# A change to a kernel

A Trainium2 kernel in raw Bass. Each change is traced through the code before it is run; then its result is given, and at the end why.

## The inputs

From the reference program:

~~~python
D_MODEL = 1024
BATCH = 1
SEQ = 512
DEPTH = 2
DEC_BATCH = 8
DEC_SEQ = 16
PAST_LEN = 128
CHUNK = 64
GROUP_W = D_MODEL // 4
HEAD_DIM = 64
N_HEADS_G = GROUP_W // HEAD_DIM
POOL_WINDOWS = (2, 4, 8, 16)
POOL_GW = GROUP_W // len(POOL_WINDOWS)
POOL_STATE = max(POOL_WINDOWS) - 1
CONV_W = 3
RWKV_DECAY_RANK = 32
RWKV_A_RANK = 32
RWKV_GATE_RANK = 64
RWKV_IN = 3 * GROUP_W + RWKV_DECAY_RANK + RWKV_A_RANK + RWKV_GATE_RANK
RWKV_SPLITS = (GROUP_W, 2 * GROUP_W, 3 * GROUP_W, 3 * GROUP_W + RWKV_DECAY_RANK,
               3 * GROUP_W + RWKV_DECAY_RANK + RWKV_A_RANK)
POOL_IN = GROUP_W
CONV_IN = 3 * GROUP_W
SB_IN = 3 * GROUP_W
PROJ_IN = POOL_IN + RWKV_IN + CONV_IN + SB_IN
PROJ_SPLITS = (POOL_IN, POOL_IN + RWKV_IN, POOL_IN + RWKV_IN + CONV_IN)
D_FF = 256 * ((8 * D_MODEL // 3 + 255) // 256)
Q_BLOCK = 128
RMS_EPS = 1e-6
GN_EPS = 64e-5
kernel_name = 'hybrid_stream_encoder_step'
_drawn_inputs = setup_inputs
def setup_inputs(seed: int = 0) -> dict:
    key = jax.random.key(seed)
    kk = jax.random.split(key, 32)
    L, D, G, H, N = DEPTH, D_MODEL, GROUP_W, N_HEADS_G, HEAD_DIM
    def nrm(i, shape, s):
        return jax.random.normal(kk[i], shape, jnp.float32) * s
    return {
        'x_prompt': nrm(0, (BATCH, SEQ, D), 1.0),
        'x_sample': nrm(1, (DEC_BATCH, DEC_SEQ, D), 1.0),
        'cache_sb_k': nrm(2, (L, DEC_BATCH, PAST_LEN, H, N), 1.0),
        'cache_sb_v': nrm(3, (L, DEC_BATCH, PAST_LEN, H, N), 1.0),
        'state_wkv': nrm(4, (L, DEC_BATCH, H, N, N), 0.5),
        'state_shift': nrm(5, (L, DEC_BATCH, RWKV_IN), 1.0),
        'state_conv': nrm(6, (L, DEC_BATCH, CONV_W - 1, G), 1.0),
        'state_pool': nrm(7, (L, DEC_BATCH, POOL_STATE, G), 1.0),
        'norm_g': 1.0 + nrm(8, (L, 6, D), 0.05),
        'ffn_w_gate': nrm(9, (L, 2, D, D_FF), D ** -0.5),
        'ffn_w_up': nrm(10, (L, 2, D, D_FF), D ** -0.5),
        'ffn_w_down': nrm(11, (L, 2, D_FF, D), D_FF ** -0.5),
        'w_in': nrm(12, (L, D, PROJ_IN), D ** -0.5),
        'w_out': nrm(13, (L, D, D), D ** -0.5),
        'pool_w': nrm(14, (L, len(POOL_WINDOWS), POOL_GW, POOL_GW), POOL_GW ** -0.5),
        'pool_scale': 1.0 + nrm(15, (L, G), 0.1),
        'rwkv_mu': jax.random.uniform(kk[16], (L, RWKV_IN), jnp.float32),
        'rwkv_w0': jax.random.uniform(kk[17], (L, G), jnp.float32, -6.0, -1.0),
        'rwkv_w2': nrm(18, (L, RWKV_DECAY_RANK, G), 0.1),
        'rwkv_a0': nrm(19, (L, G), 0.1),
        'rwkv_a2': nrm(20, (L, RWKV_A_RANK, G), 0.1),
        'rwkv_g2': nrm(21, (L, RWKV_GATE_RANK, G), RWKV_GATE_RANK ** -0.5),
        'rwkv_k_k': 1.0 + nrm(22, (L, G), 0.1),
        'rwkv_k_a': 1.0 + nrm(23, (L, G), 0.1),
        'rwkv_r_k': nrm(24, (L, H, N), 0.1),
        'rwkv_ln_w': 1.0 + nrm(25, (L, G), 0.05),
        'rwkv_ln_b': nrm(26, (L, G), 0.02),
        'conv_w': nrm(27, (L, CONV_W, G), CONV_W ** -0.5),
    }
def setup_inputs(seed=0):
    import zlib
    import numpy as np
    out = dict(_drawn_inputs(seed))
    spreads = {}
    factors = {'rwkv_ln_w': 3.159, 'rwkv_ln_b': 7.579}
    for name, (base, spread) in spreads.items():
        noise = np.random.default_rng([zlib.crc32(name.encode()), seed]).standard_normal(out[name].shape)
        drawn = base * np.exp(spread * noise) if base else spread * noise
        out[name] = __import__('jax').numpy.asarray(drawn.astype(out[name].dtype))
    for name, factor in factors.items():
        out[name] = (out[name] * factor).astype(out[name].dtype)
    return out
~~~

## The kernel

This version passes the check below. Parts that the changes do not touch are left out, as marked.

~~~python
import math
from contextlib import ExitStack
import concourse.bass as bass
from concourse import mybir
from concourse.alu_op_type import AluOpType as ALU
F32 = mybir.dt.float32
F32R = mybir.dt.float32r
ACT = mybir.ActivationFunctionType
P = 128
DEPTH, D, TP, NSTR, TS, PAST = 2, 1024, 512, 8, 16, 128
T = TP + NSTR * TS
TT = T // P
# ... lines 13 to 47 left out
NHALF = T // 2
KHALF = DC // 2
# ... lines 50 to 133 left out
def build(nc, io):
    es = ExitStack()
    with es:
        sems = {}
        def sem(name):
            name = STEP_OF[name][0] if name in STEP_OF else name
            if name not in sems:
                sems[name] = es.enter_context(nc.semaphore(name))
            return sems[name]
# ... lines 143 to 196 left out
        TS_ = sb("token_sums", [P, 3, KHALF, 2, NHALF], F32R, scope)
# ... lines 198 to 275 left out
        PS = es.enter_context(nc.psum_tensor("ps", [P, 8, 512], F32))
# ... lines 277 to 297 left out
        SECOND, FIRST, THIRD = range(3)
# ... lines 299 to 311 left out
        TBANKS = PS[:, 4:8, 0:NHALF]
# ... lines 313 to 512 left out
        def _(pool):
            def low(b, n=SLOTS, later=0):
                s, u = b % NSLOT, b // NSLOT
                pool.wait_ge(sem(f"hi_ready{s}"), u + 1 + later)
                nc.gpsimd.tensor_tensor(WLO[s][:, 0:n], RAW[s][:, 0:n], WHI[s][:, 0:n].bitcast(F32), ALU.subtract).then_inc(sem(f"lo_ready{s}"), 1)
# ... lines 518 to 531 left out
            def low_half(s, part):
                return nc.gpsimd.tensor_tensor(WLO[s][:, part], RAW[s][:, part], WHI[s][:, part].bitcast(F32), ALU.subtract)
            def sums_low(n, i, c):
# ... lines 535 to 540 left out
                nc.gpsimd.tensor_tensor(WLO[up][:], RAW[up][:], WHI[up][:].bitcast(F32), ALU.subtract).then_inc(sem(f"lo_ready{up}"), 1)
                pool.wait_ge(sem("fourth_high"), k)
                nc.gpsimd.tensor_tensor(XLO[:, X4], XRAW[:, X4], XHI[:, X4].bitcast(F32), ALU.subtract).then_inc(sem("fourth_low"), 1)
# ... lines 544 to 581 left out
        def _(act):
# ... lines 583 to 605 left out
                if i == 0:
                    act.wait_ge(sem("y_added"), adds_before(e + 1))
                else:
                    act.wait_ge(sem(f"late_added{g}"), late_count(e, i - 1))
                A(SCR[:, 0, GROUPS[g]], (YM if e % 3 == 1 else Y)[:, m, GROUPS[g]], ACT.Square).then_inc(sem(f"late_squares{g}"), 1)
            def last_squares(e, g):
                n = len(late_tiles(e))
                if g == 0:
                    act.wait_ge(sem("first_group"), first_groups(e, n))
                else:
                    after_use(tile_end(e, DC - 1))
                act.wait_ge(sem(f"late_added{g}"), late_count(e, n - 1))
                A(SCR[:, 0, GROUPS[g]], psetg(1, g), ACT.Square).then_inc(sem(f"y7_squares{g}"), 1)
            def last_copy(e):
                A((YM if e % 3 == 1 else Y)[:, DC - 1, GROUPS[1]], psetg(1, 1), ACT.Copy).then_inc(sem("y7_copied"), 1)
            def post_root(e, g):
                half = e % 3 != 1
                act.wait_ge(sem(f"norm_sums{g}"), 2 * e + 2)
                A(GCOLS[g], POST_SUMS[g], ACT.Sqrt, bias=EPSC[:, 1:2] if half else EPSC[:, 0:1], scale=(4.0 if half else 1.0) / D).then_inc(sem(f"norm_root{g}"), 1)
            def pre_root(p, g):
                act.wait_ge(sem(f"norm_sums{g}"), 2 * p + 1)
                A(GCOLS[g], PRE_SUMS[g], ACT.Sqrt, bias=EPSC[:, 0:1], scale=1.0 / D).then_inc(sem(f"norm_root{g}"), 1)
            def cross(p):
                e = p - 1
                if p:
                    late = late_tiles(e)
                    for i in range(len(late)):
                        late_squares(e, i, 0)
                        if i == 0 and p % 3 == 2:
                            round_weights(first_block(p))
                    last_squares(e, 0)
                    post_root(e, 0)
                    late_squares(e, 0, 1)
                if p == 3 * DEPTH:
                    last_squares(e, 1)
                    last_copy(e)
                    post_root(e, 1)
                    return
                b0 = first_block(p)
                if p % 3 != 2:
                    round_weights(b0)
                if p == 0:
                    round_weights(b0 + 1)
                    act.wait_ge(sem("vec_ready"), 1)
                if p == 3:
                    act.wait_ge(sem("vec_ready"), 2)
                rounds = {2: 1, 5: 2} if p else {1: 2}
                for k in range(DC):
                    x_high(p, 0, k)
                    if p and k == 1:
                        for i in range(1, len(late)):
                            late_squares(e, i, 1)
                    if p and k == 4:
                        last_squares(e, 1)
                        last_copy(e)
                    if k in rounds:
                        round_weights(b0 + rounds[k])
                for k in range(5):
                    x_square(p, 0, k)
                    if p and k == 1:
                        post_root(e, 1)
                round_weights(b0 + 3)
                for k in range(DC):
                    x_high(p, 1, k)
                    if k < 3:
                        x_square(p, 0, 5 + k)
                    x_square(p, 1, k)
                pre_root(p, 0)
                pre_root(p, 1)
            def y_square(e, m):
                act.wait_ge(sem("y_copied"), copies_before(e) + m + 1)
                if m >= 2:
                    act.wait_ge(sem("y_added"), adds_before(e) + m - 1)
                A(SGB if m else ACC[:], (YM if e % 3 == 1 else Y)[:, m, :], ACT.Square).then_inc(sem("y_squares"), 1)
            def silu(n, j):
                act.wait_ge(sem("gate_scaled"), n * FT + j + 1)
                A(SGB, SGB, ACT.Silu).then_inc(sem("silu"), 1)
            def base_second(n, l, f):
                act.wait_ge(sem("up_scaled"), n * FT + 2)
                for c in range(KHALF):
# ... lines 686 to 698 stand in the diff
                act.wait_ge(sem("gate_scaled"), i * 2 + (n * FT + c + 1))
                A(two_banks(c, A_), two_banks(c, A_), ACT.Silu).then_inc(sem("silu"), 1)
            def first_kept(n, i, c):
                act.wait_ge(sem("p1_in"), pair_count(n, i, c) + 1)
                A(P1S[:], bank(c, A_), ACT.Copy).then_inc(sem("p1_kept"), 1)
            def sums_high(n, i, c, first=False):
                k, (ug, uu) = pair_count(n, i, c) + 1, pair_blocks(n, i, c)
                gate, up = weight_slots(n, c)
                act.wait_ge(sem(f"raw_loaded{up}"), uu * 16)
                act.wait_ge(sem("up_scaled"), i * 2 + (n * FT + c - 1))
                A(weight_bank(c, B_), RAW[up][:, FRONT], ACT.Copy).then_inc(sem("a21_copied"), 1)
                act.wait_ge(sem(f"raw_loaded{gate}"), ug * 16)
                A(WHI[gate][:], RAW[gate][:], ACT.Copy).then_inc(sem(f"hi_ready{gate}"), 1)
                act.wait_ge(sem("third_weights"), k)
                A(WHI[up][:], RAW[up][:], ACT.Copy).then_inc(sem(f"hi_ready{up}"), 1)
                act.wait_ge(sem("second_weights"), k)
                if not first:
                    act.wait_ge(sem("p5_in"), k - 1)
                A(XHI[:, X1], weight_bank(c, B_), ACT.Copy).then_inc(sem("extra_highs"), 1)
                if not first:
                    act.wait_ge(sem("p6_in"), k - 1)
                A(XHI[:, X2], weight_bank(c, D_), ACT.Copy).then_inc(sem("extra_highs"), 1)
                act.wait_ge(sem("fourth_weights"), k)
                A(XHI[:, X4], XRAW[:, X4], ACT.Copy).then_inc(sem("fourth_high"), 1)
            def row_high(n, r):
                act.wait_ge(sem("hidden"), n * FT + r + 1)
                A(hidden_high(r), HU[:, r, :], ACT.Copy).then_inc(sem("hidden_hi"), 1)
            def ffn(l, f):
                n, b0, e, i0 = l * 2 + f, ffn_block(l, f), l * 3 + 2 * f, WINO_FROM // 2
                round_weights(b0 + 4)
                silu(n, 0)
                round_weights(b0 + 5)
                base_second(n, l, f)
                silu(n, 1)
                round_weights(b0 + 6)
                token_highs(n)
                round_weights(b0 + 7)
                silu(n, 2)
                sums_high(n, i0, 0, True)
                silu(n, 3)
                fourth_high(n, l, f)
                first_kept(n, i0, 0)
                sums_high(n, i0, 1)
                with act.Fori(i0, FT // 2 - 1) as i:
                    for c in (1, 2):
                        pair_silu(n, i, c - 1)
                        first_kept(n, i, c)
                        sums_high(n, i, c + 1)
                i, w = FT // 2 - 1, (n + 1) * WINO
                pair_silu(n, i, 0)
                first_kept(n, i, 1)
                act.wait_ge(sem("p6_in"), w)
                for r in range(4):
                    row_high(n, r)
                round_down(l, f, 0)
                act.wait_ge(sem("p5_in"), w)
                for r in range(4, 8):
                    row_high(n, r)
                round_down(l, f, 1)
                act.wait_ge(sem("p7_in"), w)
                for r in range(8, HI_TURNED):
                    row_high(n, r)
                pair_silu(n, i, 1)
                act.wait_ge(sem("p3_in"), w)
                for r in range(HI_TURNED, FT):
                    if r == 17:
                        round_down(l, f, 2)
                    row_high(n, r)
                for m in range(6):
                    for q in (range(3, 8), (8,))[m] if m < 2 else range(3 * m + 3, 3 * m + 6):
                        round_down(l, f, q)
                    y_square(e, m)
                for q in range(21, 24):
                    round_down(l, f, q)
            act.wait_ge(sem("zeroed"), 1)
            for l in range(DEPTH):
                for name, (r, n) in VEC.items():
                    src = io["norm_g" if name == "norm_g" else ("rwkv_" + name if name not in ("pool_scale", "conv_w") else name)][l]
                    if name in ("norm_g", "conv_w"):
                        src = src.rearrange("s (c p) -> s c p", p=P).rearrange("s c p -> (s c) p")
# ... lines 779 to 960 left out
        def _(dve):
# ... lines 962 to 984 left out
            def cross(p):
# ... lines 986 to 1012 left out
                    if ks[0] == 0:
                        dve.wait_ge(sem(f"norm_spread{g}"), 2 * e + 2)
                    if ks[0] == 0 and g == 1:
                        dve.wait_ge(sem("y7_copied"), p)
                    fence()
                    for n, k in enumerate(ks):
                        spread_y(g, k, n)
                    fence()
                    for n, k in enumerate(ks):
                        add_x(g, k, n)
                def h_low(g, k):
                    c = DC - 1 - k
                    dve.wait_ge(sem(f"h_hi{g}"), p * DC + k + 1)
                    V.scalar_tensor_tensor(out=H[:, c, 1, GROUPS[g]], in0=XT[:, c, GROUPS[g]], scalar=vec(l1, "norm_g", 2 * s1 * DC + c),
                                           in1=H[:, c, 0, GROUPS[g]].bitcast(F32), op0=ALU.mult, op1=ALU.subtract).then_inc(sem(f"h_ready{g}"), 1)
                def pre_rstd(g):
                    dve.wait_ge(sem(f"norm_root{g}"), 2 * p + 1)
                    diagonal(g).then_inc(sem(f"norm_diag{g}"), 1)
                def rstd_kept(g):
                    dve.wait_ge(sem(f"norm_spread{g}"), 2 * p + 1)
                    V.tensor_copy(ACC[:, GROUPS[g]].rearrange("p (i n) -> p i n", n=P), PRE_SPREAD[g])
                if p:
                    n = len(late_tiles(e))
                    for i in range(n):
                        late(i, 0)
                    dve.wait_ge(sem("y7_squares0"), e + 1)
                    V.tensor_copy(Yb[:, DC - 1, GROUPS[0]], psetg(1, 0))
                    post_rstd(0)
                    late(0, 1)
                if p == 3 * DEPTH:
                    for ks in ((0, 1), (2, 3), (4, 5), (6, 7)):
                        x_chunks(0, ks)
                    post_rstd(1)
                    dve.wait_ge(sem("norm_spread1"), 2 * e + 2)
                    dve.wait_ge(sem("y7_copied"), p)
                    for k in range(DC):
                        c = DC - 1 - k
                        V.scalar_tensor_tensor(out=Yb[:, c, GROUPS[1]], in0=Yb[:, c, GROUPS[1]], scalar=vec(l0, "norm_g", (2 * s0 + 1) * DC + c),
                                               in1=POST_SPREAD[1], op0=ALU.mult, op1=ALU.mult).then_inc(sem("last_terms"), 1)
                    dve.wait_ge(sem("rows_in"), TT)
                    for h, b in enumerate(ROW_BANKS[PT]):
                        V.tensor_copy(IO[:, PT, h * 512:(h + 1) * 512], PS[:, b, :])
                    fence().then_inc(sem("sample_rows"), 1)
                    return
                x_chunks(0, (0,))
                x_chunks(0, (1,))
                if p:
                    for i in range(1, n):
                        late(i, 1)
                for k in (2, 4, 6):
                    x_chunks(0, (k, k + 1))
                for k in range(3):
                    h_low(0, k)
                if p:
                    post_rstd(1)
                for k in (0, 2, 4, 6):
                    x_chunks(1, (k, k + 1))
                for k in range(3, DC):
                    h_low(0, k)
                for k in range(DC):
                    h_low(1, k)
                pre_rstd(0)
                pre_rstd(1)
                rstd_kept(0)
                rstd_kept(1)
                fence()
            def gate_up(n, b0, j):
                for k, (dst, name) in enumerate(((SGB, "gate_scaled"), (HB, "up_scaled"))):
                    after_use(b0 + 2 * j + k)
                    V.tensor_tensor(dst, pset(2 * (j % 2) + k), ACC[:], ALU.mult).then_inc(sem(name), 1)
                fence()
            def gated(n, j):
                dve.wait_ge(sem("silu"), n * FT + j + 1)
                V.tensor_tensor(HU[:, j, :], HB, SGB, ALU.mult)
                fence().then_inc(sem("hidden"), 1)
            def token_sums(n, l, f):
                g = [vec(l, "norm_g", 4 * f * DC + c) for c in range(DC)]
                dve.wait_ge(sem("token_base"), n + 1)
                for c in range(KHALF):
                    V.scalar_tensor_tensor(out=TURNED_RAW[:, FIRST, c, 1, :], in0=XT[:, c, EARLY], scalar=g[c], in1=TBANKS[:, c], op0=ALU.mult, op1=ALU.subtract)
# ... lines 1093 to 1109 stand in the diff
                fence().then_inc(sem("token_lows"), 1)
            def fourth_low(n):
                dve.wait_ge(sem("token_fourth_high"), n + 1)
                V.tensor_tensor(H[:, FRONT, 1, LATE], T4RAW[:], H[:, FRONT, 0, LATE].bitcast(F32), ALU.subtract)
                fence().then_inc(sem("token_fourth_low"), 1)
            def pair_gated(n, i, c):
                dve.wait_ge(sem("silu"), i * 2 + (n * FT + c + 1))
                V.tensor_tensor(by_half(HU[:, i * 2 + c, :]), two_banks(c, A_), by_half(HB), ALU.mult)
                fence().then_inc(sem("hidden"), 1)
            def weight_sums(n, i, c):
                k, (ug, uu) = pair_count(n, i, c) + 1, pair_blocks(n, i, c)
                gate, up = weight_slots(n, c)
                dve.wait_ge(sem("a21_copied"), k)
                dve.wait_ge(sem(f"raw_loaded{gate}"), ug * 16)
                V.tensor_tensor(RAW[up][:, FRONT], RAW[gate][:, FRONT], weight_bank(c, B_), ALU.subtract)
                fence()
                V.scalar_tensor_tensor(out=weight_bank(c, B_), in0=weight_bank(c, B_), scalar=-1.0, in1=RAW[up][:, REAR], op0=ALU.mult, op1=ALU.subtract)
                fence().then_inc(sem("third_weights"), 1)
                V.scalar_tensor_tensor(out=weight_bank(c, D_), in0=weight_bank(c, B_), scalar=-1.0, in1=RAW[gate][:, FRONT], op0=ALU.mult, op1=ALU.subtract)
                fence().then_inc(sem("second_weights"), 1)
            def extra_lows(n, i, c):
                k = pair_count(n, i, c) * 2
                for x, b in ((X1, B_), (X2, D_)):
                    dve.wait_ge(sem("extra_highs"), k + x + 1)
                    V.tensor_tensor(XLO[:, x], weight_bank(c, b), XHI[:, x].bitcast(F32), ALU.subtract).then_inc(sem("extra_lows"), 1)
            def fourth_weights(n, i, c):
                V.tensor_tensor(XRAW[:, X4], RAW[weight_slots(n, c)[0]][:, REAR], weight_bank(c, D_), ALU.subtract)
                fence().then_inc(sem("fourth_weights"), 1)
            def row_low(n, r):
                dve.wait_ge(sem("hidden_hi"), n * FT + r + 1)
                V.tensor_tensor(HLO[:, r, :], HU[:, r, :], hidden_high(r).bitcast(F32), ALU.subtract)
                fence().then_inc(sem("hidden_split"), 1)
            def row_lows(n, rows):
                for r in rows:
                    row_low(n, r)
            def second_sum(n, i, c):
                k = pair_count(n, i, c) + 1
                dve.wait_ge(sem("p6_in"), k)
                dve.wait_ge(sem("p1_kept"), k)
                V.tensor_tensor(U2S[:], bank(c, B_), P1S[:], ALU.add).then_inc(sem("u2_kept"), 1)
            def third_sum(n, i, c):
                k = pair_count(n, i, c) + 1
                dve.wait_ge(sem("p7_in"), k)
                V.tensor_tensor(U3S[:], bank(c, B_), P1S[:], ALU.add)
                fence()
                V.tensor_tensor(bank(c, B_), bank(c, C_), U3S[:], ALU.add).then_inc(sem("c22_made"), 1)
            def up_out(n, i, c):
                dve.wait_ge(sem(f"block_used{weight_slots(n, c)[1]}"), pair_blocks(n, i, c)[1])
                V.tensor_tensor(bank(c, D_), bank(c, D_), U3S[:], ALU.add)
                fence()
                V.tensor_tensor(by_half(HB), two_banks(c, D_), by_half(ACC[:]), ALU.mult)
                fence().then_inc(sem("up_scaled"), 1)
            def gate_sum(n, i, c):
                dve.wait_ge(sem("p3_in"), pair_count(n, i, c) + 1)
                V.tensor_tensor(bank(c, C_), bank(c, C_), U2S[:], ALU.add)
            def gate_out(n, i, c):
                fence()
                dve.wait_ge(sem(f"block_used{weight_slots(n, c)[0]}"), pair_blocks(n, i, c)[0])
                V.tensor_tensor(two_banks(c, A_), two_banks(c, A_), by_half(ACC[:]), ALU.mult)
                fence().then_inc(sem("gate_scaled"), 1)
            def pair_evac(n, i, c, first=False):
                second_sum(n, i, c)
                if first:
                    fourth_low(n)
                else:
                    pair_gated(n, i, c - 1)
                weight_sums(n, i, c + 1)
                third_sum(n, i, c)
                extra_lows(n, i, c + 1)
                up_out(n, i, c)
                gate_sum(n, i, c)
                fourth_weights(n, i, c + 1)
                gate_out(n, i, c)
            def ffn(l, f):
                n, b0, i0 = l * 2 + f, ffn_block(l, f), WINO_FROM // 2
                gate_up(n, b0, 0)
                gated(n, 0)
                gate_up(n, b0, 1)
                token_sums(n, l, f)
                gate_up(n, b0, 2)
                gated(n, 2)
# ... lines 1191 to 1194 left out
                gated(n, 3)
# ... lines 1196 to 1234 left out
            for l in range(DEPTH):
# ... lines 1236 to 1250 left out
                def token_shift(t):
                    c = W_RWKV[t] - GC
                    xp, xs = XS[:, c, 0:TP], XS[:, c, TP:T].rearrange("p (b t) -> p b t", b=NSTR)
                    V.tensor_tensor(xp, RWP[:, c, 0:TP], RWP[:, c, 1:1 + TP], ALU.subtract)
                    V.tensor_tensor(xs, RWS[:, c, :, 0:TS], RWS[:, c, :, 1:1 + TS], ALU.subtract)
# ... lines 1256 to 1300 left out
                V.tensor_tensor(CSP[:], CS[:], CSP[:], ALU.subtract)
# ... lines 1302 to 1363 left out
                for g in range(GC):
# ... lines 1365 to 1373 left out
                    for e in range(2):
                        pr = slice(64 * e, 64 * e + 64)
                        sp_, ss_ = bufs[e]
                        V.scalar_tensor_tensor(out=DIF[pr, g, 0:TP], in0=sp_[pr, POOL_ST:], scalar=IW[pr, g:g + 1], in1=PBP[pr, g, POOL_ST:], op0=ALU.mult, op1=ALU.subtract)
                        V.scalar_tensor_tensor(out=DIF[pr, g, TP:T].rearrange("p (b t) -> p b t", b=NSTR), in0=ss_[pr, :, POOL_ST:], scalar=IW[pr, g:g + 1], in1=PBS[pr, g, :, POOL_ST:], op0=ALU.mult, op1=ALU.subtract)
# ... lines 1379 to 1383 left out
                    V.tensor_tensor(DIF[:, g, 0:16], DIF[:, g, 0:16], PBP[:, g, POOL_ST:POOL_ST + 16], ALU.subtract)
# ... lines 1385 to 1426 left out
                for u in range(UNITS):
# ... lines 1428 to 1439 left out
                    if u == UNITS - 5:
                        dve.wait_ge(sem("conv_hi"), nth(l, "conv_hi"))
                        V.tensor_tensor(H[:, 4:6, 1, :], CV[:, 4:6, :], H[:, 4:6, 0, :].bitcast(F32), ALU.subtract)
                    if u == UNITS - 2:
                        dve.wait_ge(sem("pool_hi"), nth(l, "pool_hi"))
                        V.tensor_tensor(H[:, 0:2, 1, :], CV[:, 2:4, :], H[:, 0:2, 0, :].bitcast(F32), ALU.subtract)
# ... lines 1446 to 1448 left out
                V.tensor_tensor(attn_rows(1, 1), PROMPT_OUT[1], attn_rows(1, 0).bitcast(F32), ALU.subtract)
# ... lines 1450 to 1453 left out
                V.tensor_tensor(H[:, 6:8, 1, TP:T], SAMPLE_OUT, H[:, 6:8, 0, TP:T].bitcast(F32), ALU.subtract)
                dve.wait_ge(sem("attn_hi"), nth(l, "attn_hi"))
                V.tensor_tensor(attn_rows(0, 1), PROMPT_OUT[0], attn_rows(0, 0).bitcast(F32), ALU.subtract)
                fence().then_inc(sem("attn_split"), 1)
                dve.wait_ge(sem("masks_loaded"), (l + 1) * 16)
                def intra(p, k, within):
                    lanes = PAIRS[p]
                    if k < len(lanes):
# ... lines 1462 to 1474 left out
                        V.tensor_tensor(X[:, a], every_head(EYE), X[:, a], ALU.subtract)
                        fence().then_inc(sem(f"inv_ready{a}"), 1)
                        V.tensor_tensor(XTR[:, slot], every_head(EYE), XTR[:, slot], ALU.subtract).then_inc(sem(f"xt_ready{a}"), 1)
# ... lines 1478 to 1494 left out
                    for a, t in lanes:
                        if v + 1 < LEVELS[p]:
                            dve.wait_ge(sem(f"x_update_in{a}"), lane_count(l, p, a, PROMPT_LEVELS - 1, SAMPLE_LEVELS - 1) + v + 1)
                            V.tensor_tensor(X[:, a].rearrange("p j n -> p (j n)"), X[:, a].rearrange("p j n -> p (j n)"), PS[:, 4 + 2 * a, G:2 * G], ALU.subtract).then_inc(sem(f"inv_ready{a}"), 1)
                        dve.wait_ge(sem(f"xt_update_in{a}"), lane_count(l, p, a, PROMPT_LEVELS, SAMPLE_LEVELS) + v + 1)
                        xt = XTR[:, t % 4].rearrange("p j n -> p (j n)")
                        V.tensor_tensor(xt, xt, PS[:, 5 + 2 * a, 0:G], ALU.subtract).then_inc(sem(f"xt_ready{a}"), 1)
# ... lines 1502 to 1569 left out
                for ts, done in zip(PARTS, ("yr_hi", "sample_yr_hi")):
                    dve.wait_ge(sem(done), nth(l, done))
                    V.tensor_tensor(H[:, 2:4, 1, ts], SCR[:, :, ts], H[:, 2:4, 0, ts].bitcast(F32), ALU.subtract)
# ... lines 1573 to 1578 left out
        def _(pe):
# ... lines 1580 to 1599 left out
            def token_sums(out, g, bufs):
# ... lines 1601 to 1604 left out
            def post_sums(e, g):
                pe.wait_ge(sem(f"y7_squares{g}"), e + 1)
                token_sums(POST_SUMS[g], g, (ACC, SGB)).then_inc(sem(f"norm_sums{g}"), 1)
# ... lines 1608 to 1610 left out
            def pre_sums(p, g):
                pe.wait_ge(sem(f"squares_summed{g}"), (p + 1) * (DC - 1))
                token_sums(PRE_SUMS[g], g, (ACC,)).then_inc(sem(f"norm_sums{g}"), 1)
# ... lines 1614 to 1694 left out
            def summed_pair(n, i, c):
# ... lines 1696 to 1702 left out
                half_product(bank(c, B_), XHI[:, X2], XLO[:, X2], TS_[:, SECOND]).then_inc(sem("p6_in"), 1)
                half_product(bank(c, C_), XHI[:, X1], XLO[:, X1], TS_[:, FIRST]).then_inc(sem("p5_in"), 1)
                pe.wait_ge(sem(f"lo_ready{up}"), uu)
                pe.wait_ge(sem("u2_kept"), k)
                half_product(bank(c, B_), WHI[up][:, FRONT], WLO[up][:, FRONT], TS_[:, THIRD], first=False).then_inc(sem("p7_in"), 1)
# ... lines 1708 to 1716 left out
            def ffn(l, f):
                n, e, b0 = l * 2 + f, l * 3 + 2 * f, ffn_block(l, f)
                for j in range(2, WINO_FROM):
                    pe.wait_ge(sem("gate_scaled"), n * FT + j - 1)
                    pe.wait_ge(sem("up_scaled"), n * FT + j - 1)
                    if j == 3:
                        pe.wait_ge(sem("token_banks_read"), n + 1)
# ... lines 1724 to 2309 left out
~~~

## The check

Each version is built for the chip and then run in the instruction-level simulator with its race detector on. The run must end, and the outputs must be finite and agree with the reference within bounds. A version can fail by a data race, a semaphore race, a deadlock, NaN or inf, wrong values, a read of memory that it has not written, or a refusal by the build. The simulator fills memory that was never written with NaN and refuses most reads of bytes that still belong to an earlier tile. The race detector takes semaphore waits and drains, with what follows from them, as order. Queue order serves between TensorE's matmuls and transposes, except in the row-tile case below; on another engine it does not order a compute instruction's write after an earlier compute instruction's read, whatever the distance. It also counts as data races, when nothing orders them, two engines on one PSUM bank and 32-partition quadrant, reads included; two matmuls from different row tiles of one tiling mode into one bank and quadrant; and two Pool instructions in which different Q7 cores both read or both write the same 16 partitions, the cores being counted from each operand's start partition. A wait on an engine's compute instruction covers its earlier compute instructions. Most reads of SBUF or PSUM bytes last written under another tensor's name are refused, padding included.

## Change 1, to the kernel above

~~~diff
--- before.py
+++ after.py
@@ -686,13 +686,14 @@
                     end = A(TBANKS[:, c], XT[:, c, LATE], ACT.Copy, scale=vec(l, "norm_g", 4 * f * DC + c))
                 end.then_inc(sem("token_base"), 1)
             def token_highs(n):
-                act.wait_ge(sem("token_sums"), 3 * n + 1)
+                act.wait_ge(sem("token_sums"), 4 * n + 1)
                 A(TS_[:, FIRST, :, 0, :], TURNED_RAW[:, FIRST, :, 1, :], ACT.Copy).then_inc(sem("token_highs"), 1)
-                act.wait_ge(sem("token_sums"), 3 * n + 2)
+                act.wait_ge(sem("token_sums"), 4 * n + 2)
                 A(TS_[:, THIRD, :, 0, :], TBANKS, ACT.Copy).then_inc(sem("token_highs"), 1)
+                act.wait_ge(sem("token_sums"), 4 * n + 3)
                 A(TS_[:, SECOND, :, 0, :], TURNED_RAW[:, SECOND, :, 1, :], ACT.Copy).then_inc(sem("token_highs"), 1)
             def fourth_high(n, l, f):
-                act.wait_ge(sem("token_sums"), 3 * n + 3)
+                act.wait_ge(sem("token_sums"), 4 * n + 4)
                 after_use(ffn_block(l, f) + 7)
                 A(H[:, FRONT, 0, LATE], T4RAW[:], ACT.Copy).then_inc(sem("token_fourth_high"), 1)
             def pair_silu(n, i, c):
@@ -1093,17 +1094,17 @@
                 fence().then_inc(sem("token_sums"), 1)
                 for c in range(KHALF):
                     V.scalar_tensor_tensor(out=TBANKS[:, c], in0=XT[:, KHALF + c, LATE], scalar=g[KHALF + c], in1=TBANKS[:, c], op0=ALU.mult, op1=ALU.subtract)
-                fence()
+                fence().then_inc(sem("token_sums"), 1)
+                gated(n, 1)
+                dve.wait_ge(sem("token_highs"), 3 * n + 2)
                 for c in range(KHALF):
                     V.scalar_tensor_tensor(out=TURNED_RAW[:, SECOND, c, 1, :], in0=XT[:, c, EARLY], scalar=g[c], in1=TBANKS[:, c], op0=ALU.mult, op1=ALU.add)
                 fence().then_inc(sem("token_sums"), 1)
-                gated(n, 1)
+                V.tensor_tensor(TS_[:, THIRD, :, 1, :], TBANKS, TS_[:, THIRD, :, 0, :].bitcast(F32), ALU.subtract)
+                fence().then_inc(sem("token_banks_read"), 1)
                 for c in range(KHALF):
                     V.scalar_tensor_tensor(out=T4RAW[:, c, :], in0=XT[:, KHALF + c, EARLY], scalar=g[KHALF + c], in1=TURNED_RAW[:, SECOND, c, 1, :], op0=ALU.mult, op1=ALU.subtract)
                 fence().then_inc(sem("token_sums"), 1)
-                dve.wait_ge(sem("token_highs"), 3 * n + 2)
-                V.tensor_tensor(TS_[:, THIRD, :, 1, :], TBANKS, TS_[:, THIRD, :, 0, :].bitcast(F32), ALU.subtract)
-                fence().then_inc(sem("token_banks_read"), 1)
                 V.tensor_tensor(TS_[:, FIRST, :, 1, :], TURNED_RAW[:, FIRST, :, 1, :], TS_[:, FIRST, :, 0, :].bitcast(F32), ALU.subtract)
                 dve.wait_ge(sem("token_highs"), 3 * n + 3)
                 V.tensor_tensor(TS_[:, SECOND, :, 1, :], TURNED_RAW[:, SECOND, :, 1, :], TS_[:, SECOND, :, 0, :].bitcast(F32), ALU.subtract)
~~~

### Trace

1. The diff, hunk by hunk.
 - ACT `token_highs`: the waits on `token_sums` go from `3n+1`, `3n+2` to `4n+1`, `4n+2`, and a new wait for `4n+3` stands before the SECOND copy.
 - ACT `fourth_high`: `3n+3` becomes `4n+4`.
 - DVE `token_sums`: the fence after the in-place `TBANKS` update (PSUM banks 4-7) gains an increment.
 - `gated(n, 1)` and the wait for `token_highs` `3n+2` move ahead of the SECOND sum.
 - The THIRD low and `token_banks_read` move ahead of `T4RAW`.

2. Count of `token_sums`. The printed increments per call are FIRST, THIRD (new), SECOND and `T4RAW`, four in all. For n=0 they give 1, 2, 3, 4; for n=1, 5 to 8; for n=3, 13 to 16. ACT waits 1, 2, 3, 4 at n=0 and 13, 14, 15, 16 at n=3. Each wait names the step it needs. Every printed increment comes from a DVE fence in queue order, so different increments cannot race to meet one wait. `token_highs` still rises three per call, so `3n+2` still means the THIRD copy.

3. Can DVE and ACT wait on each other for ever? DVE issues FIRST (4n+1), THIRD (4n+2), then `gated(n, 1)`, which waits for `silu` at n*FT+2. ACT issues `base_second`, `silu(n, 1)`, `round_weights(b0 + 6)`, `token_highs(n)`. `silu(n, 1)` needs `gate_scaled` n*FT+2, which `gate_up(n, b0, 1)` supplied before. ACT's first two copies then need only 4n+1 and 4n+2, both given ahead of DVE's wait. DVE resumes at 3n+2 and gives 4n+3; ACT's third copy resumes. `fourth_high` needs 4n+4, which follows with only fences between.

4. Could `round_weights(b0 + 6)` need something now held back? Its body is left out. What moved behind the `token_highs` wait is SECOND and `T4RAW`; their printed consumers are `token_highs` and `fourth_high`, both after that rounding. `token_banks_read` already stood behind the same wait, so PE's j=3 block gets no new dependency. No cycle follows from the printed lines.

5. Does any bank of 4-7 see two engines at once? ACT writes `TBANKS` in `base_second`, and DVE waits for `token_base`. DVE updates them and fences; ACT reads them in the THIRD copy after 4n+2. Meanwhile DVE runs `gated(n, 1)`, whose operands are `HU`, `HB` and `SGB`, the first two used with SBUF-style row splits and none written as a bank. DVE's next reads, the SECOND sum and the THIRD low, follow `dve.wait_ge(sem("token_highs"), 3 * n + 2)`, which marks the ACT read complete. This closes the PSUM collision that the Trainium skill's PSUM page describes, reads against reads included. With the new early increment and no such wait, the SECOND sum would have collided; the wait precedes it.

6. Can PE overwrite the banks before the SECOND sum reads them? PE's j=3 block waits for `token_banks_read` n+1. That increment now sits on the fence after the THIRD low, with the SECOND sum and its own fence earlier. `T4RAW`, moved behind it, reads `XT`, `TURNED_RAW` and the scalars `g`, not `TBANKS`. The j=2 block uses `pset(0)` and `pset(1)`; `gate_up` reads 2 and 3 for odd j, the pair under `TBANKS`. ACT's read is covered transitively through DVE's wait.

7. Same-engine hazards on DVE. The vector page says that a drain gap does not make a read after write safe without a semaphore or similar, so fences matter. THIRD write to SECOND read: fence between. SECOND write to `T4RAW` read: its counted fence and another. `T4RAW` to `fourth_high`: fence with 4n+4. The SECOND low, which follows `T4RAW`'s read, has that fence ahead and waits for `token_highs` 3n+3.

8. Aliases: `TURNED_RAW` is defined in a left-out line and has the index shape of `TS_`. Could the THIRD low now destroy SECOND raw before `T4RAW` reads it? In the earlier order the THIRD low also ran before the SECOND low read `TURNED_RAW[:, SECOND, :, 1, :]`, and correct values there required those bytes to survive. Could `gated(n, 1)` disturb anything? Earlier it ran between SECOND's write and `T4RAW`'s read, so row 1 of `HU` is disjoint from SECOND raw; FIRST raw was live across it in both orders.

9. The THIRD low reads `TS_[:, THIRD, :, 0, :]`, written by ACT under that name before 3n+2. ACT's SECOND copy may run beside the THIRD low: it reads SECOND raw and writes the SECOND high slot, disjoint from THIRD slot 1 and `TBANKS`. `T4RAW` beside that copy is two reads of SECOND raw in different engines. Operands are unchanged, so legality and arithmetic stay.

10. Forecast: a pass. The riskiest new access is the SECOND sum's read of `TBANKS` after ACT has been released to read the same banks; the `token_highs` 3n+2 wait closes it. The remaining doubt is an unprinted wait on `token_sums`, or an unprinted alias.

Verdict before the run: it passes the check (chance of passing: 91 in 100).

### Result

The version passed the check.

## Why change 1 passed

A near version failed with a data race:

~~~text
PsumBankConflict: PSUM bank conflict (core 0): DVE READ(ps) and the earlier Activation READ(ps) both use PSUM bank 4, partitions 0-31, and nothing orders them: the earlier instruction is Activation instruction #71 and engine DVE is only synchronized with Activation instructions through #67.
Prior Instruction I-1880 : ACT Activation wait:S[token_sums]>=2 out=[dt.float32r@token_sums_set+5120:[[7680, 128], [640, 4], [1, 320]]] in=[dt.float32@ps_set+2048:[[4096, 128], [512, 4], [1, 320]], 0, 1, 0] func=ActivationFunctionType.Copy  update:S[token_highs]++1
[cut]
~~~

From that version to this one:

~~~diff
--- before.py
+++ after.py
@@ -1096,11 +1096,11 @@
                     V.scalar_tensor_tensor(out=TBANKS[:, c], in0=XT[:, KHALF + c, LATE], scalar=g[KHALF + c], in1=TBANKS[:, c], op0=ALU.mult, op1=ALU.subtract)
                 fence().then_inc(sem("token_sums"), 1)
+                gated(n, 1)
+                dve.wait_ge(sem("token_highs"), 3 * n + 2)
                 for c in range(KHALF):
                     V.scalar_tensor_tensor(out=TURNED_RAW[:, SECOND, c, 1, :], in0=XT[:, c, EARLY], scalar=g[c], in1=TBANKS[:, c], op0=ALU.mult, op1=ALU.add)
                 fence().then_inc(sem("token_sums"), 1)
-                dve.wait_ge(sem("token_highs"), 3 * n + 2)
                 V.tensor_tensor(TS_[:, THIRD, :, 1, :], TBANKS, TS_[:, THIRD, :, 0, :].bitcast(F32), ALU.subtract)
                 fence().then_inc(sem("token_banks_read"), 1)
-                gated(n, 1)
                 for c in range(KHALF):
                     V.scalar_tensor_tensor(out=T4RAW[:, c, :], in0=XT[:, KHALF + c, EARLY], scalar=g[KHALF + c], in1=TURNED_RAW[:, SECOND, c, 1, :], op0=ALU.mult, op1=ALU.subtract)
~~~

The change lets ACT's `THIRD` copy of `TBANKS` start one step earlier. In the passing kernel it waited for `3 * n + 2`, which the fence after the `SECOND` sum supplied, so DVE had finished its read of the banks. Now `4 * n + 2` comes from the fence after the in-place update, and ACT may read banks 4 to 7 while DVE still has the `SECOND` sum to do.

The order holds because `dve.wait_ge(sem("token_highs"), 3 * n + 2)` now stands before that sum. `token_highs` reaches that value when the `THIRD` copy completes.

The near version had the early increment but kept the wait after the sum. Its message names ACT I-1880, waiting for `token_sums` 2 and reading bank 4, against a DVE read that nothing orders. The DVE instruction is not printed, but the `SECOND` sum is the only printed DVE read of those banks that stood between the early increment and the wait.

The deciding rule is in the check and in the Trainium skill's PSUM page: two engines on one bank and 32-partition quadrant must be ordered, reads included.

PE stays behind `token_banks_read`, which follows the `SECOND` sum and the `THIRD` low. The counts agree: four increments per call, waits `4 * n + 1` to `4 * n + 4`. `gated(n, 1)` needs only `silu(n, 1)`, issued before `token_highs(n)`, so no cycle forms.

On a chip. No chip run of this version is shown, and a pass in the simulator leaves that open.

The trace in hindsight. The forecast was right. Step 5 decided it: it named the collision of the early ACT read with the `SECOND` sum and the wait that closes it.

Step 3 is false where it says 4n+4 "follows with only fences between". After the 4n+3 increment come the `THIRD` low and four `T4RAW` instructions (the access pattern of `TBANKS` in the message has four chunks) besides the fences; none of them adds a semaphore wait, so the finding stands.

Step 4 rested on the left-out body of `round_weights`, step 6 on the unprinted `pset`, step 8 on the unprinted definition of `TURNED_RAW`. The pass settles, for the simulator, the doubts about unprinted waits and aliases.

To carry over. When a semaphore increment is moved earlier so that ACT may read PSUM banks sooner, check every DVE read of those banks that used to precede the increment and now follows it: it now needs a wait for ACT's read to complete, even though both only read.
